# A change to a kernel

A Trainium2 kernel in raw Bass for eight cores. Each change is traced through the code before it is run; then its result is given, and at the end why.

## The inputs

From the reference program:

~~~python
D_MODEL = 1024
BATCH = 1
SEQ = 512
DEPTH = 1
CHUNK = 64
Q_BLOCK = 128
HEAD_DIM = 64
N_HEADS_FOX = D_MODEL // (2 * HEAD_DIM)
N_HEADS_DIFF = D_MODEL // (2 * HEAD_DIM)
FOX_WIDTH = N_HEADS_FOX * HEAD_DIM
DIFF_WIDTH = N_HEADS_DIFF * HEAD_DIM
MIX_WIDTH = FOX_WIDTH + DIFF_WIDTH
DIFF_HALF = HEAD_DIM // 2
IN_PROJ_WIDTH = 3 * FOX_WIDTH + N_HEADS_FOX + 3 * DIFF_WIDTH
REL_BUCKETS = 32
REL_MAX_DIST = 128
PLE_DIM = 256
PEER_HEADS = 8
PEER_N_KEYS = 128
PEER_N_EXPERTS = PEER_N_KEYS * PEER_N_KEYS
PEER_KEY_DIM = 256
PEER_TOPK = 16
PEER_TOKEN_BLOCK = 128
EPS = 1e-6
NEG_INF = -1e30
kernel_name = "fox_diffattn_peer_hybrid_layer"
_drawn_inputs = setup_inputs
def setup_inputs(seed: int = 0) -> dict:
    key = jax.random.key(seed)
    ks = jax.random.split(key, 32)
    nrm = lambda k, shape, scale: jax.random.normal(k, shape, jnp.float32) * scale
    gain = lambda k, shape: 1.0 + 0.1 * jax.random.normal(k, shape, jnp.float32)
    return {
        "x": nrm(ks[0], (BATCH, SEQ, D_MODEL), 1.0),
        "p": nrm(ks[1], (DEPTH, BATCH, SEQ, PLE_DIM), 1.0),
        "mix_norm": gain(ks[2], (DEPTH, D_MODEL)),
        "w_in": nrm(ks[3], (DEPTH, D_MODEL, IN_PROJ_WIDTH), D_MODEL ** -0.5),
        "b_f": 3.0 + 0.5 * jax.random.normal(ks[4], (DEPTH, N_HEADS_FOX), jnp.float32),
        "fox_q_gain": gain(ks[5], (DEPTH, HEAD_DIM)),
        "fox_k_gain": gain(ks[6], (DEPTH, HEAD_DIM)),
        "diff_q_gain": gain(ks[7], (DEPTH, DIFF_HALF)),
        "diff_k_gain": gain(ks[8], (DEPTH, DIFF_HALF)),
        "lambda_q1": nrm(ks[9], (DEPTH, DIFF_HALF), 0.1),
        "lambda_k1": nrm(ks[10], (DEPTH, DIFF_HALF), 0.1),
        "lambda_q2": nrm(ks[11], (DEPTH, DIFF_HALF), 0.1),
        "lambda_k2": nrm(ks[12], (DEPTH, DIFF_HALF), 0.1),
        "diff_sub_gain": gain(ks[13], (DEPTH, HEAD_DIM)),
        "rel_bias_table": nrm(ks[14], (REL_BUCKETS, N_HEADS_DIFF), 0.5),
        "w_out": nrm(ks[15], (DEPTH, MIX_WIDTH, D_MODEL), MIX_WIDTH ** -0.5),
        "peer_norm": gain(ks[16], (DEPTH, D_MODEL)),
        "peer_w_query": nrm(ks[17], (DEPTH, D_MODEL, PEER_HEADS * PEER_KEY_DIM), D_MODEL ** -0.5),
        "peer_sub_keys": nrm(ks[18], (DEPTH, PEER_HEADS, 2, PEER_N_KEYS, PEER_KEY_DIM // 2),
                             (PEER_KEY_DIM // 2) ** -0.5),
        "peer_expert_in": nrm(ks[19], (DEPTH, PEER_N_EXPERTS, D_MODEL), D_MODEL ** -0.5),
        "peer_expert_out": nrm(ks[20], (DEPTH, PEER_N_EXPERTS, D_MODEL), 0.5),
        "ple_norm": gain(ks[21], (DEPTH, D_MODEL)),
        "ple_w_gate": nrm(ks[22], (DEPTH, D_MODEL, D_MODEL), D_MODEL ** -0.5),
        "ple_w_proj": nrm(ks[23], (DEPTH, PLE_DIM, D_MODEL), PLE_DIM ** -0.5),
    }
def setup_inputs(seed=0):
    import zlib
    import numpy as np
    out = dict(_drawn_inputs(seed))
    spreads = {}
    factors = {'lambda_q2': 3.573, 'ple_norm': 3.442}
    for name, (base, spread) in spreads.items():
        noise = np.random.default_rng([zlib.crc32(name.encode()), seed]).standard_normal(out[name].shape)
        drawn = base * np.exp(spread * noise) if base else spread * noise
        out[name] = __import__('jax').numpy.asarray(drawn.astype(out[name].dtype))
    for name, factor in factors.items():
        out[name] = (out[name] * factor).astype(out[name].dtype)
    return out
~~~

## The kernel

This version passes the check below. Parts that the changes do not touch are left out, as marked.

~~~python
from contextlib import ExitStack
import numpy as np
import concourse.bass as bass
from concourse import mybir
ALU = mybir.AluOpType
ACT = mybir.ActivationFunctionType
AX_X = mybir.AxisListType.X
F32 = mybir.dt.float32
F32R = mybir.dt.float32r
U32 = mybir.dt.uint32
CORES = 8
P = 128
SEQ = 512
D = 1024
OWN = SEQ // CORES
# ... lines 16 to 21 left out
TILES = SEQ // P
CHUNKS = D // P
HEAD = 64
HALF = HEAD // 2
HEADS = 8
PAIRS = HEADS // 2
# ... lines 28 to 30 left out
NEAR = MAX_DIST + OWN
# ... lines 32 to 39 left out
STEPS = HEADS // 2
ROUNDS = HEADS // QUARTERS
QUERY_BYTES = CHUNKS * 4 * KEY_DIM * 4
# ... lines 43 to 51 left out
UNITS = TILES + 2 * PAIRS + TILES
K_UNIT = TILES
VD_UNIT = TILES + 2 * PAIRS
BLOCKS = 16
K_BLOCK, VD_BLOCK = 4, 12
RAW_RING, SPLIT_RING = 3, 5
DVE_BLOCKS = (0, 1, 2, 3)
P_RING = 4
LOW_AT = 32
IDENT, MEAN64, MEAN32, SAME, IDENT2, IOTA, TURN = 0, 128, 256, 384, 512, 576, 592
CONST_COLS = 720
def slot(b):
    return (b - BLOCKS) % SPLIT_RING - 1 if (b - BLOCKS) % SPLIT_RING else SPLIT_RING - 1
def layer(nc, x_t, x, x_own_t, x_own, consts, own_masks, rows8, cols, peer_rows, lambdas, b_f, bucket_hot, rel_table,
          w_blocks, w_forget, w_q, w_out, w_query, sub_keys, experts, w_gate, w_proj, p_t, out,
          rel_flat):
    with ExitStack() as whole:
        def sem(name):
            return whole.enter_context(nc.semaphore(name))
        at = [(nc.sbuf_base + 31) // 32 * 32]
        def sb(name, shape, dtype=F32):
            size = int(np.prod(shape[1:])) * 4
            t = nc.alloc_sbuf_tensor_at(name, shape, dtype, offset=at[0])
            at[0] += (size + 31) // 32 * 32
            assert at[0] <= nc.sbuf_usable_end, (name, at[0] - nc.sbuf_usable_end)
            return t
        def sb_at(name, shape, offset, end, dtype=F32):
            size = int(np.prod(shape[1:])) * 4
            assert offset + size <= end, (name, offset + size - end)
            return nc.alloc_sbuf_tensor_at(name, shape, dtype, offset=offset)
# ... lines 82 to 88 stand in the diff
        col = sb("col", [P, 24])
        QF_G, KF_G, QD_G, KD_G, SUB_G = 0, 1, 2, 3, 4
        OWN_G = (8, 16)
        small = sb("small", [P, 76])
# ... lines 93 to 96 left out
        eps, sign = small[:, 64:65], small[:, 65:66]
# ... lines 98 to 100 left out
        inv = sb("inv", [P, 12])
        early_at = at[0]
        w_query0 = sb("w_query0", [P, CHUNKS, 2, 2 * KEY_DIM])
        early_end = at[0]
# ... lines 105 to 111 stand in the diff
        x_dup1 = sb_at("x_dup1", [P, D], sk_at, at[0])
        c_rows = sb_at("c_rows", [P, SEQ], sk_at, at[0], F32R)
        hot_raw = sb_at("hot_raw", [LOW_AT + HEADS, PAIRS * P], early_at + 7 * SEQ * 4, early_end)
        e_rows = sb_at("e_rows", [P, SEQ], early_at + 7 * SEQ * 4, early_end, F32R)
        head_hot = sb_at("head_hot", [P, PAIRS, P], sk_at + SEQ * 4, at[0], F32R)
        own_c = sb_at("own_c", [HEADS, 2, OWN], sk_at + 2 * SEQ * 4, at[0])
        rel_sb = sb_at("rel_sb", [P, REL_COLS // P, HEADS], sk_at + 2 * SEQ * 4 + P * 4, at[0])
        own_forward = sb_at("own_forward", [P, HEADS], sk_at + 2 * SEQ * 4 + P * 8, at[0])
        late_at = at[0]
        nT_hi = sb("nT_hi", [P, CHUNKS, SEQ], F32R)
        nT_lo = sb("nT_lo", [P, CHUNKS, SEQ], F32R)
# ... lines 123 to 126 left out
        near_bias = sb("near_bias", [P, NEAR, HEADS])
# ... lines 128 to 130 left out
        w_f_parts = sb_at("w_f_parts", [P, CHUNKS, P], w_p_at, at[0], F32R)
        gate_at = at[0]
        f_mask = sb("f_mask", [P, SEQ])
        q_hot = sb("q_hot", [P, 2 * PAIRS, P])
        kT = sb("kT", [P, 2, SEQ])
        k_sq_at = at[0]
        k_sq = sb("k_sq", [P, SEQ])
        k_lo = sb_at("k_lo", [P, SEQ], k_sq_at, at[0], F32R)
        k_hi = sb("k_hi", [P, SEQ], F32R)
        mean_hi = sb("mean_hi", [P, 2, P], F32R)
        k_ri = sb("k_ri", [P, SEQ])
# ... lines 142 to 144 left out
        v_sb = sb("v_sb", [P, TILES, FOX_WIDTH])
        p_at = at[0]
        p_sb = sb("p_sb", [P, P_RING, SEQ])
        lam_tmp = sb_at("lam_tmp", [P, 64], p_at, at[0])
        lam_row = sb_at("lam_row", [P, 4 * HALF], p_at + 256, at[0])
        w_f = sb_at("w_f", [P, CHUNKS, HEADS], p_at + 1024, at[0])
        bf = sb_at("bf", [HEADS, 1], p_at + 2048, at[0])
        hot = sb_at("hot", [BUCKETS, REL_COLS], p_at + 2080, at[0])
        table = sb_at("table", [BUCKETS, HEADS], p_at + 2080 + REL_COLS * 4, at[0])
        mean_diag = sb_at("mean_diag", [P, TILES, P], p_at + 3 * SEQ * 4, at[0])
        pT_at = at[0]
        pT = sb("pT", [P, PAIRS, TILES, P])
        q_sq = sb_at("q_sq", [P, 512], pT_at + 2048, at[0])
# ... lines 158 to 164 stand in the diff
        x_raw = sb("x_raw", [P, CHUNKS, X_AT + SEQ])
        x_sb = sb("x_sb", [P, TILES, D])
        wq_sb = sb_at("wq_sb", [P, CHUNKS, D], wide_at, at[0])
        w_o = sb_at("w_o", [P, CHUNKS, D], wide_at, at[0])
        end = at[0]
        at[0] = late_at
        w_query_late = sb("w_query_late", [P, STEPS - 2, CHUNKS, 2, 2 * KEY_DIM])
        turned_ring = sb_at("turned_ring", [P, 2 * (STEPS - 2), 2 * D], late_at, at[0])
        w_g_late = sb("w_g_late", [P, CHUNKS - EARLY_GATES, D])
# ... lines 174 to 180 left out
        at[0] = bias_at - QUERY_BYTES
        w_query1 = sb("w_query1", [P, CHUNKS, 2, 2 * KEY_DIM])
        query_ring = sb_at("query_ring", [P, 2, 2 * D], at[0] - QUERY_BYTES, at[0])
        w_query_of = [w_query0, w_query1] + [w_query_late[:, k] for k in range(STEPS - 2)]
        w_g_first = sb_at("w_g_first", [P, D], bias_at, w_p_at)
        at[0] = gate_at
        w_g_early = sb("w_g_early", [P, EARLY_GATES - 1, D])
        assert at[0] <= v_at
        at[0] = v_at
# ... lines 190 to 221 left out
        small_in, x_in = sem("small_in"), [sem(f"x_in{i}") for i in range(TILES)]
# ... lines 223 to 225 left out
        wquery_in = [sem(f"wquery_in{k}") for k in range(STEPS)]
        sk_in, own_in, wg_in, ple_in = sem("sk_in"), sem("own_in"), sem("wg_in"), sem("ple_in")
        mask_in, late_in = sem("mask_in"), sem("late_in")
        rel_moved, bias_ready = sem("rel_moved"), sem("bias_ready")
        filled, eps_ready = sem("filled"), sem("eps_ready")
        ones_ready = sem("ones_ready")
        x_sq, x_mean, x_ln, x_ri, own_ri = sem("x_sq"), sem("x_mean"), sem("x_ln"), sem("x_ri"), sem("own_ri")
        own_ps = sem("own_ps")
# ... lines 234 to 240 stand in the diff
        f_done, f_step, c_ready, c_moved = sem("f_done"), sem("f_step"), sem("c_ready"), sem("c_moved")
        f_low = sem("f_low")
        rel_ps, rel_out = sem("rel_ps"), sem("rel_out")
        lam_step, lam_exp, scaled = sem("lam_step"), sem("lam_exp"), sem("scaled")
        proj_done, v_out = sem("proj_done"), sem("v_out")
        q_sums = sem("q_sums")
        q_ps, q_step, q_rt, q_turned, q_ready = sem("q_ps"), sem("q_step"), sem("q_rt"), sem("q_turned"), sem("q_ready")
        k_squared, k_mean, k_ln, k_inv, k_ready = (sem("k_squared"), sem("k_mean"), sem("k_ln"), sem("k_inv"),
# ... lines 249 to 251 left out
        s_done, s_far, s_max, s_neg, s_shift = sem("s_done"), sem("s_far"), sem("s_max"), sem("s_neg"), sem("s_shift")
        p_ready, t_inv, diag_ready = sem("p_ready"), sem("t_inv"), sem("diag_ready")
        pT_done, pT_ready, o_done, o_out = sem("pT_done"), sem("pT_ready"), sem("o_done"), sem("o_out")
# ... lines 255 to 269 left out
        gate_ps, gated, lifted, added, stored = sem("gate_ps"), sem("gated"), sem("lifted"), sem("added"), sem("stored")
        OUT_BANKS, MS_BANKS, TURN_BANKS, DUP_BANK, QY_BANKS = (6, 1), (7, 5), (2, 3), 3, (4, 5)
        QYT_BANK, Y_BANKS, GATE_BANKS, PLE_BANK = 6, (7, 4), (0, 1), 6
        S_BANKS, PT_BANK, PROJ_BANK, MEAN_BANK, O_BANK = (0, 1), 2, 4, 6, 7
# ... lines 274 to 282 stand in the diff
        TURNED_ORDER = (0, 2, 4, 6, 1, 3, 5, 7)
        PICKS_FROM = (0, 1, 8) + tuple(range(TOPK, PICKS, TOPK))
        COPY_AT = (14, 18)
# ... lines 286 to 291 left out
        def low_made(engine, b):
            if b in DVE_BLOCKS:
                engine.wait_ge(dve_lo_made, b + 2)
            else:
                engine.wait_ge(lo_made, b - K_BLOCK + 1)
        def slot_free(engine, b):
            if b < K_BLOCK - 1:
                engine.wait_ge(vf_part, b + 1)
            else:
                engine.wait_ge(proj_done, TILES if b < K_BLOCK else K_UNIT + b - K_BLOCK + 1)
        def quarter(r):
            return slice(r * GROUP, (r + 1) * GROUP)
        def columns(r):
            return slice(r * QUARTER_D, (r + 1) * QUARTER_D)
# ... lines 306 to 313 left out
        with nc.Block("layer") as block:
            @block.sync
            def _(sp):
                def load_block(b):
                    if b >= RAW_RING:
                        low_made(sp, b - RAW_RING)
                    sp.dma_start(w_raw[:, b % RAW_RING, :], w_blocks[b]).then_inc(raw_in[b % RAW_RING], 16)
# ... lines 321 to 327 left out
                def load_first_query(first, last):
                    sp.dma_start(w_query0[:, first:last].rearrange("p c s n -> p (c s n)"),
                                 w_query[0][:, first * 4 * KEY_DIM:last * 4 * KEY_DIM]).then_inc(wquery_in[0], 16)
                def load_keys(rnd):
                    half = ROUNDS * QUARTERS * KEYS
                    sp.dma_start(sk[:, rnd].rearrange("p s c n -> p (s c n)"),
                                 sub_keys[:, rnd * half:(rnd + 1) * half]).then_inc(sk_in, 16)
                def load_out_weights(k):
                    sp.dma_start(w_o[:, 2 * k:2 * k + 2, :],
                                 w_out.rearrange("(c p) n -> p c n", p=P)[:, 2 * k:2 * k + 2, :]).then_inc(wo_in[k], 16)
# ... lines 338 to 343 left out
                load_block(1)
# ... lines 345 to 347 left out
                load_block(2)
                load_turned(4, 6, 8)
                load_block(3)
                sp.dma_start(con[:], consts).then_inc(con_in, 16)
                sp.dma_start(fz[:, 5, :], rows8[:, 0:SEQ]).then_inc(small_in, 16)
                sp.dma_start(bf[:], b_f).then_inc(small_in, 16)
                for i in range(TILES):
# ... lines 355 to 357 left out
                for at_row in (0, LOW_AT):
                    sp.dma_start(hot_raw[at_row:at_row + HEADS, :], rows8[:, SEQ:]).then_inc(small_in, 16)
                load_block(K_BLOCK)
# ... lines 361 to 364 left out
                sp.wait_ge(n_lo, CHUNKS)
                sp.wait_ge(n_own_ready, 1)
                for k in range(2):
                    load_query_weights(k)
                load_block(K_BLOCK + 1)
                sp.wait_ge(x_sq, TILES)
# ... lines 371 to 390 stand in the diff
                    if b == K_BLOCK + 8:
                        sp.dma_start(w_p[:], w_proj.rearrange("(c p) n -> p c n", p=P)).then_inc(ple_in, 16)
# ... lines 393 to 410 stand in the diff
                sp.wait_ge(proj_done, UNITS)
                for k in range(2, STEPS):
                    sp.dma_start(w_query_late[:, k - 2].rearrange("p c s n -> p (c s n)"),
                                 w_query[k]).then_inc(wquery_in[k], 16)
# ... lines 415 to 420 left out
            def _(pool):
# ... lines 422 to 424 left out
                nc.gpsimd.memset(q_hot[:], 0.0).then_inc(filled, 1)
                nc.gpsimd.memset(sign[0:OWN], 1.0).then_inc(filled, 1)
# ... lines 427 to 441 left out
                low_part(K_BLOCK)
                pool.wait_ge(con_in, 16)
                nc.gpsimd.tensor_copy(mean_hi[:].rearrange("p m q -> p (m q)"),
                                      con[:, MEAN64:MEAN32 + P]).then_inc(hot_ready, 1)
# ... lines 446 to 448 left out
                pool.wait_ge(hot_ready, 2)
                nc.gpsimd.memset(e_rows[:].bitcast(F32), 0.0).then_inc(e_zero, 1)
                low_part(K_BLOCK + 1)
# ... lines 452 to 462 stand in the diff
                        low_part(b)
                pool.wait_ge(h_ps, 2)
                for j in range(PICKS):
# ... lines 466 to 469 left out
                    elif j >= FIRST_RING:
# ... lines 471 to 482 left out
            def _(pe):
# ... lines 484 to 488 left out
                def value_chunk(c):
                    b, s = c // 2, slice(c % 2 * 512, (c % 2 + 1) * 512)
# ... lines 491 to 496 left out
                    if c < CHUNKS - 1:
                        for i in range(TILES):
                            product(i, nT_hi, hi, c == 0, False)
                        pe.wait_ge(n_lo, c + 1)
                        for i in range(TILES):
# ... lines 502 to 522 left out
                def turn_means():
                    pe.wait_ge(ones_ready, 1)
                    pe.wait_ge(mean_turn, TILES)
# ... lines 526 to 529 left out
                def wide_chunk(u, c):
# ... lines 531 to 542 left out
                    pe.wait_ge(lo_made, b - K_BLOCK + 1)
# ... lines 544 to 549 left out
                    else:
                        i = u % TILES
# ... lines 552 to 557 left out
                def narrow(bank, width, chunks, weight, stationary, n_chunks=CHUNKS, first=0):
                    for c in chunks:
                        for half in range(2):
                            t = nc.tensor.matmul(banks[half * OWN:(half + 1) * OWN, bank, 0:width], stationary(c),
                                                 weight(c, half), start=(c == first), stop=(c == n_chunks - 1))
                    return t
                def key_means(n):
# ... lines 565 to 574 left out
                    nc.tensor.matmul(banks[:, MEAN_BANK, :], mean, k_lo[:], start=False, stop=True).then_inc(k_mean, 1)
                def pair_scores(n):
                    if n < PAIRS:
# ... lines 578 to 581 left out
                        if n == 0:
                            pe.wait_ge(hot_ready, 2)
                            pe.wait_ge(c_moved, 5)
                            pe.wait_ge(q_ready, 6)
                        nc.tensor.matmul(banks[:, S_BANKS[n % 2], :], q_hot[:, n, :], keys, start=True, stop=False)
                        nc.tensor.matmul(banks[:, S_BANKS[n % 2], :], head_hot[:, n, :], c_rows[:], start=False, stop=True).then_inc(s_done, 1)
                        return
                    pe.wait_ge(s_max, score_of(n))
# ... lines 590 to 617 stand in the diff
                    at_col = n * OWN
                    for i in tiles:
                        for g in range(2):
                            s = slice(g * OWN, (g + 1) * OWN)
                            t = nc.tensor.matmul(banks[s, O_BANK, at_col:at_col + OWN],
                                                 v_sb[:, i, m * P + g * HEAD:m * P + (g + 1) * HEAD], pT[:, m, i, s],
                                                 start=(first and i == 0), stop=(i == TILES - 1), skip_group_check=True)
                    if last:
                        t.then_inc(o_done, 1)
                def fox_values(n):
                    pe.wait_ge(pT_ready, n + 1)
                    pe.wait_ge(v_out, TILES)
                    if n == 0:
                        pe.wait_ge(q_ready, 6)
                    times_values(n, range(TILES), True, True)
                def diff_values(i):
                    pe.wait_ge(pT_ready, 2 * PAIRS)
                    pe.wait_ge(v_out, TILES + i + 1)
                    if i == 0:
                        pe.wait_ge(o_out, 1)
                    for n in range(PAIRS, 2 * PAIRS):
                        times_values(n, [i], n == PAIRS, i == TILES - 1 and n == 2 * PAIRS - 1)
                def queries():
# ... lines 641 to 646 left out
                    t.then_inc(q_ps, 1)
                def turn_queries():
# ... lines 649 to 651 left out
                    for j in range(PAIRS):
                        t = nc.tensor.transpose(banks[:, QT_BANK, j * P:(j + 1) * P], q_tok[:, j * P:(j + 1) * P], ident)
# ... lines 654 to 660 left out
                def own_forget():
                    pe.wait_ge(c_ready, 4)
                    nc.tensor.matmul(banks[:, C_BANK, 0:HEADS], own_c[:].rearrange("g a t -> g (a t)"),
                                     con[0:HEADS, IDENT:IDENT + HEADS], start=True, stop=True).then_inc(c_moved, 1)
                    pe.wait_ge(c_moved, 2)
                    nc.tensor.matmul(banks[:, C_BANK, 0:HEADS], con[OWN:P, TURN:TURN + P], own_forward[OWN:P, :],
                                     start=True, stop=True).then_inc(c_moved, 1)
                def own_inverse_rms():
                    pe.wait_ge(con_in, 16)
                    pe.wait_ge(x_ri, 1)
                    nc.tensor.matmul(banks[:, REL_BANK, 0:1], con[OWN:P, TURN:TURN + P], rstd[OWN:P, TILES - 1:TILES],
                                     start=True, stop=True).then_inc(own_ps, 1)
                between = {}
                def after(u, c, step, *args):
                    between.setdefault((u, c), []).append((step, args))
                after(K_UNIT, 1, turn_means)
                after(K_UNIT, 3, own_inverse_rms)
                after(K_UNIT, 7, queries)
                after(K_UNIT, 7, key_means, 0)
                after(K_UNIT + 1, 5, own_forget)
                after(K_UNIT + 2, 1, turn_queries)
                for n in range(2 * PAIRS):
                    u = K_UNIT + n
                    if n:
                        after(u + 1, 3, key_means, n)
                    if n == 0:
                        after(u + 2, 5, pair_scores, n)
                        after(u + 3, 1, turn_weights, n)
                        after(u + 3, 6, fox_values, n)
                    elif n < PAIRS:
                        after(u + 2, 0, pair_scores, n)
                        after(u + 2, 6, turn_weights, n)
# ... lines 693 to 701 stand in the diff
                    forget_chunk(c)
                    if c == 1:
                        distances()
                for u in range(K_UNIT, UNITS):
                    for c in range(CHUNKS):
# ... lines 707 to 709 left out
                def by_quarters(bank, chunks, weight, stationary, first, last, at_col=0, width=QUARTER_D):
                    for c in chunks:
                        for r in range(QUARTERS):
                            t = nc.tensor.matmul(banks[quarter(r), bank, at_col:at_col + width], stationary(c),
                                                 weight(c, r), start=(c == first), stop=(c == last))
                    return t
                def project_out(g, chunks):
                    return by_quarters(OUT_BANKS[g], chunks, lambda c, r: w_o[:, c, columns(r)],
                                       lambda c: oT[:, c, g * GROUP:(g + 1) * GROUP], 0, CHUNKS - 1)
# ... lines 719 to 721 left out
                diff_values(TILES - 1)
# ... lines 723 to 727 left out
                nc.tensor.matmul(banks[:, PROJ_BANK, 0:PAIRS * OWN], con[:, MEAN64:MEAN64 + P],
# ... lines 729 to 735 left out
                def own_mean(k):
                    pe.wait_ge(m_sq, k + 1)
                    nc.tensor.matmul(banks[:, MS_BANKS[k // GROUPS], k:k + 1], con[:, SAME:SAME + P],
                                     own_ssq[:, k:k + 1], start=True, stop=True).then_inc(m_ps, 1)
                def turn_own(k):
                    if k == GROUPS:
                        pe.wait_ge(dup_out, 4)
                    for j in range(2):
                        pe.wait_ge(h_ready, 2 * k + j + 1)
                        if k:
                            pe.wait_ge(own_T, 2 * k + j - 1)
                        nc.tensor.transpose(banks[:, TURN_BANKS[j], 0:P], h[:, k % GROUPS, j * P:(j + 1) * P],
                                            ident).then_inc(own_turned, 1)
                def own_chunk(g, c):
# ... lines 750 to 756 stand in the diff
                    for j in range(2):
                        pe.wait_ge(own_T, 2 * g + j + 1)
                        t = by_quarters(QY_BANKS[k % 2], range(j, CHUNKS, 2),
                                        lambda c, r: w_query_of[2 * rnd + r // 2][:, c, r % 2, :],
                                        lambda c: own_chunk(g, c), 0, CHUNKS - 1)
                    t.then_inc(qy_ps, 1)
                def turn_query(k):
# ... lines 764 to 766 left out
                    for c in range(2):
                        t = nc.tensor.transpose(banks[:, QYT_BANK, c * P:(c + 1) * P],
                                                q_own[:, k % 2, c * P:(c + 1) * P], ident)
                    t.then_inc(qy_turned, 1)
                def query_scores(k):
# ... lines 772 to 775 left out
                    elif k == 1:
                        pe.wait_ge(h_ready, 4)
                    for c in range(2):
                        for r in range(QUARTERS):
                            t = nc.tensor.matmul(banks[quarter(r), S_BANKS[k % 2], c * KEYS:(c + 1) * KEYS],
# ... lines 781 to 783 left out
                def copy_tokens(g, half):
# ... lines 785 to 789 left out
                    for part in range(2):
# ... lines 791 to 793 left out
                        nc.tensor.matmul(banks[:, DUP_BANK, part * QUARTER_D:(part + 1) * QUARTER_D],
                                         con[quarter(r), SAME:SAME + P], n_sb[quarter(r), g, :], start=True,
# ... lines 796 to 863 left out
            def _(act):
# ... lines 865 to 921 left out
                def key_squares(n):
                    act.wait_ge(proj_done, K_UNIT + n + 1)
                    if n:
                        act.wait_ge(k_mean, n)
                    for squares in (k_sq, k_hi):
                        nc.scalar.activation(squares[:], banks[:, PROJ_BANK + n % 2, :], ACT.Square).then_inc(k_squared, 1)
                def key_inverse(n):
                    act.wait_ge(k_mean, n + 1)
# ... lines 930 to 934 left out
                def key_high_rows(n):
                    act.wait_ge(k_ready, n + 1)
                    if n > PAIRS:
                        act.wait_ge(s_done, score_of(n))
                    for g in range(2):
                        s = slice(g * HEAD, (g + 1) * HEAD)
                        nc.scalar.copy(k_parts[s, g, :], kT[s, n % 2, :]).then_inc(k_high_rows, 1)
# ... lines 942 to 962 left out
                act.wait_ge(o_done, PAIRS + 1)
# ... lines 964 to 979 left out
                def query_out(k):
# ... lines 981 to 994 left out
                    nc.scalar.copy(scores[:, k].rearrange("p c n -> p (c n)"),
                                   banks[:, S_BANKS[k % 2], 0:2 * KEYS]).then_inc(sc_out, 1)
# ... lines 997 to 1046 left out
            def _(dve):
# ... lines 1048 to 1052 left out
                def value_out(t, u):
                    dve.wait_ge(proj_done, u + 1)
                    if t == 0:
                        dve.wait_ge(x_ri, 1)
                    if t >= TILES:
                        dve.wait_ge(o_done, PAIRS)
                    bank = PROJ_BANK + u % 2 if t >= TILES else VF_BANKS[t]
                    nc.vector.tensor_scalar(v_sb[:, t % TILES, :], banks[:, bank, :], rstd[:, t % TILES:t % TILES + 1],
                                            None, ALU.mult).then_inc(v_out, 1)
# ... lines 1062 to 1091 left out
                dve.wait_ge(x_sq, TILES)
                nc.vector.tensor_scalar(mean_eps, ssq, 1.0 / D, EPS, ALU.mult, ALU.add).then_inc(x_mean, 1)
# ... lines 1094 to 1103 left out
                dve.wait_ge(e_zero, 1)
# ... lines 1105 to 1113 left out
                nc.vector.tensor_tensor(fz[:, 0, :], banks[0:HEADS, F_BANK, :], fz[:, 3, :], ALU.add).then_inc(f_step, 1)
# ... lines 1115 to 1119 left out
                nc.vector.tensor_scalar(fz[:, 3, :], fz[:, 0, :], bf[:, 0:1], 0.0, ALU.add, ALU.min).then_inc(f_step, 1)
                nc.vector.tensor_scalar(col[:, QF_G:QF_G + 1], col[:, QF_G:QF_G + 1], col[:, KF_G:KF_G + 1],
                                        HEAD ** -0.5, ALU.mult, ALU.mult).then_inc(scaled, 1)
# ... lines 1123 to 1130 left out
                for j in range(2):
                    nc.vector.tensor_reduce(lam[:, j:j + 1], lam_tmp[:, 32 * j:32 * j + 32], AX_X,
                                            ALU.add).then_inc(lam_step, 1)
# ... lines 1134 to 1140 left out
                nc.vector.tensor_tensor_scan(fz[:, 2, :], fz[:, 0, :], fz[:, 3, :], 0.0, ALU.mult,
                                             ALU.add).then_inc(f_step, 1)
# ... lines 1143 to 1149 left out
                for half in range(2):
                    nc.vector.tensor_copy(own_c[:, half, :], fz[:, 2, OWN_AT:SEQ]).then_inc(c_ready, 1)
                dve.wait_ge(c_moved, 1)
                nc.vector.tensor_copy(own_forward[:], banks[:, C_BANK, 0:HEADS]).then_inc(c_moved, 1)
                dve.wait_ge(c_moved, 3)
                for half in range(2):
                    s = slice(half * OWN, (half + 1) * OWN)
                    nc.vector.tensor_copy(c_col[s, :], banks[s, C_BANK, half:HEADS:2]).then_inc(c_moved, 1)
                dve.wait_ge(q_ps, 1)
# ... lines 1159 to 1163 left out
                nc.vector.tensor_reduce(q_ms[0:OWN, 0, 0:8], q_sq[0:OWN].rearrange("p (g d) -> p g d", d=HEAD), AX_X,
                                        ALU.add).then_inc(q_sums, 1)
                nc.vector.tensor_reduce(q_ms[OWN:P, 0, :], q_sq[OWN:P].rearrange("p (g d) -> p g d", d=HALF), AX_X,
                                        ALU.add).then_inc(q_sums, 1)
                dve.wait_ge(q_sums, 2)
                nc.vector.tensor_scalar(q_ms[0:OWN, 1, :].rearrange("p (g a) -> p g a", a=2),
                                        q_ms[0:OWN, 0, 0:8].unsqueeze(2).to_broadcast([OWN, 8, 2]), 1.0 / HEAD, None,
# ... lines 1171 to 1178 left out
                def sign_of_tiles():
# ... lines 1180 to 1182 left out
                    nc.vector.tensor_scalar(sign[OWN:P], lam[OWN:P, 4:5], -LAMBDA_INIT, None,
                                            ALU.add).then_inc(lam_step, 1)
                def spread_queries():
# ... lines 1186 to 1189 left out
                    for g in range(2):
                        s = slice(g * HEAD, (g + 1) * HEAD)
                        nc.vector.tensor_scalar(q_hot[s, 0:PAIRS, g * OWN:(g + 1) * OWN], turned_q[s, :, 0:OWN],
                                                col[s, QF_G:QF_G + 1], None, ALU.mult).then_inc(q_ready, 1)
                    for r in range(4):
                        s, m = slice(r * HALF, (r + 1) * HALF), r % 2
                        nc.vector.tensor_scalar(q_hot[s, PAIRS:, m * OWN:(m + 1) * OWN], turned_q[s, :, OWN:P],
                                                col[s, QD_G:QD_G + 1], None, ALU.mult).then_inc(q_ready, 1)
                def key_norm(n):
                    dve.wait_ge(k_inv, n + 1)
                    if 2 <= n < PAIRS + 2:
                        dve.wait_ge(s_done, n - 1)
                    nc.vector.tensor_tensor(kT[:, n % 2, :], banks[:, PROJ_BANK + n % 2, :], k_ri[:],
                                            ALU.mult).then_inc(k_ready, 1)
                def split_queries(part):
                    dve.wait_ge(q_ready, 6)
                    for g in range(2) if part == 0 else ():
                        s = slice(g * HEAD, (g + 1) * HEAD)
                        nc.vector.tensor_copy(q_high[s, g], q_hot[s, PAIRS:, :]).then_inc(q_parts, 1)
                    if part:
# ... lines 1210 to 1216 stand in the diff
                    for g in range(2):
                        s, other = slice(g * HEAD, (g + 1) * HEAD), slice((1 - g) * HEAD, (2 - g) * HEAD)
                        dve.wait_ge(k_high_rows, 2 * (n - PAIRS) + g + 1)
                        nc.vector.tensor_tensor(k_parts[other, g, :], kT[s, n % 2, :], k_parts[s, g, :].bitcast(F32),
                                                ALU.subtract).then_inc(k_low_rows, 1)
                def score_max(n, g):
                    s = score_of(n, g)
# ... lines 1224 to 1230 stand in the diff
                        dve.wait_ge(bias_ready, n - PAIRS + 1)
                    if not fox_pair:
                        near = near_bias[:, :, 2 * (n - PAIRS) + g]
                        farthest = far_top[:, s % P_RING:s % P_RING + 1]
                        nc.vector.tensor_tensor_reduce(out=p_sb[:, s % P_RING, 0:FAR], in0=banks[:, S_BANKS[g], 0:FAR],
                                                       in1=d_mask[:, 0:FAR], scale=1.0, scalar=LOWEST, op0=ALU.add,
                                                       op1=ALU.max, accum_out=farthest).then_inc(s_far, 1)
                        nc.vector.tensor_tensor_reduce(out=p_sb[:, s % P_RING, FAR:], in0=banks[:, S_BANKS[g], FAR:],
                                                       in1=near, scale=1.0, scalar=LOWEST, op0=ALU.add,
# ... lines 1240 to 1245 left out
                    nc.vector.tensor_tensor_reduce(out=p_sb[:, s % P_RING, :], in0=banks[:, S_BANKS[n % 2], :],
                                                   in1=f_mask[:], scale=1.0, scalar=LOWEST, op0=ALU.add, op1=ALU.max,
                                                   accum_out=top[:, s:s + 1]).then_inc(s_max, 1)
                    dve.wait_ge(s_max, s + 1)
                    nc.vector.tensor_scalar(shift0[:, n:n + 1], top[:, s:s + 1], c_col[:, n:n + 1], -1.0, ALU.add,
                                            ALU.mult).then_inc(s_neg, 1)
                    dve.wait_ge(s_neg, n + 1)
                    nc.vector.tensor_tensor(shift[:, s:s + 1], shift0[:, n:n + 1], c_col[:, n:n + 1],
                                            ALU.add).then_inc(s_shift, 1)
                def weight_diag(n, g):
# ... lines 1256 to 1258 left out
                    dve.wait_ge(p_ready, s + 1)
                    nc.vector.reciprocal(inv[:, s:s + 1], total[:, s:s + 1]).then_inc(t_inv, 1)
                    dve.wait_ge(t_inv, s + 1)
                    if n < PAIRS:
# ... lines 1263 to 1278 stand in the diff
                                          banks[:, O_BANK, 0:PAIRS * OWN]).then_inc(o_out, 1)
                def pair_weights(n):
                    for g in range(tiles_of(n)):
                        score_max(n, g)
                    for g in range(tiles_of(n)):
                        weight_diag(n, g)
# ... lines 1285 to 1288 left out
                key_norm(1)
                pair_weights(0)
                weights_out(0)
                split_queries(0)
# ... lines 1293 to 1310 stand in the diff
                nc.vector.scalar_tensor_tensor(out=oT[:, PAIRS:, :].rearrange("p n t -> p (n t)"),
                                               in0=banks[:, O_BANK, PAIRS * OWN:], scalar=col[:, SUB_G:SUB_G + 1],
                                               in1=o_sq[:].rearrange("p n t -> p (n t)"), op0=ALU.mult,
                                               op1=ALU.mult).then_inc(sub_done, 1)
                def lift(k, bank):
                    for j in range(2):
                        half = h[:, k % GROUPS, j * P:(j + 1) * P]
                        nc.vector.tensor_tensor(half, half, banks[:, bank, j * P:(j + 1) * P],
                                                ALU.add).then_inc(h_ready, 1)
# ... lines 1320 to 1340 left out
                def choose(k):
# ... lines 1342 to 1346 left out
                    def each(op, after=(0, 0)):
                        done = []
                        for c in range(2):
                            if after[c]:
                                dve.wait_ge(top_step, after[c])
# ... lines 1352 to 1354 left out
                    def decode(first, last, side):
# ... lines 1356 to 1372 left out
                        nc.vector.scalar_tensor_tensor(out=idx[:, k * TOPK + first:k * TOPK + last], in0=key[:, 0, 0:n],
                                                       scalar=float(KEYS), in1=key[:, 1, 0:n], op0=ALU.mult,
                                                       op1=ALU.add).then_inc(idx_ready, 1)
                        if k == STEPS - 1:
                            dve.wait_ge(idx_ready, STEPS + 2)
                            for part in range(2):
                                nc.vector.tensor_scalar(idx_parts[:, part:part + 1], idx[:, PICKS - 1:], 2, part,
                                                        ALU.mult, ALU.add).then_inc(idx_ready, 1)
# ... lines 1381 to 1458 left out
                def embedded(g):
# ... lines 1460 to 1463 left out
                    nc.vector.tensor_tensor(res[:, g], gate[:, g], h[:, g], ALU.add).then_inc(added, 1)
# ... lines 1465 to 1513 left out
def kernel(x, p, mix_norm, w_in, b_f, fox_q_gain, fox_k_gain, diff_q_gain, diff_k_gain, lambda_q1,
# ... lines 1515 to 1561 left out
    for core in range(CORES):
# ... lines 1563 to 1565 left out
        arrays = dict(shared, x=rolled, x_t=np.concatenate([gains, rolled.T], axis=1).reshape(CHUNKS, P, X_AT + SEQ),
                      x_own_t=tokens[own][::-1].T.reshape(CHUNKS, P, OWN).transpose(1, 0, 2).reshape(P, -1),
                      x_own=by_quarters(tokens[own][::-1]),
                      own_masks=masks, rows8=rows, p_t=embeds[own][::-1].T)
        in_maps.append({f"in_{name}": np.ascontiguousarray(arrays[name]) for name in _PARTS})
    nc = bacc.Bacc("TRN2", target_bir_lowering=False, num_devices=CORES)
    args = [nc.dram_tensor(f"in_{name}", in_maps[0][f"in_{name}"].shape, F32, kind="ExternalInput").ap()
            for name in _PARTS]
    args.append(nc.dram_tensor("out", (P, HALF_D), F32, kind="ExternalOutput").ap())
    args.append(nc.dram_tensor("rel_flat", (REL_COLS, HEADS), F32).ap())
# ... lines 1576 to 1580 left out
~~~

## The check

Each version is built for the chip and then run in the instruction-level simulator with its race detector on. The run must end, and the outputs must be finite and agree with the reference within bounds. A version can fail by a data race, a semaphore race, a deadlock, NaN or inf, wrong values, a read of memory that it has not written, or a refusal by the build. The simulator fills memory that was never written with NaN and refuses most reads of bytes that still belong to an earlier tile.

## Change 1, to the kernel above

~~~diff
--- before.py
+++ after.py
@@ -82,7 +82,6 @@
         banks = whole.enter_context(nc.psum_tensor("banks", [P, 8, 512], F32))
         con = sb("con", [P, CONST_COLS])
         ident = con[:, IDENT:IDENT + P]
-        ident2 = con[:, IDENT2:IDENT2 + OWN]
         ident4 = con[:, SAME:SAME + GROUP]
         h = sb("h", [P, GROUPS, QUARTER_D])
         peer_row = sb("peer_row", [P, QUARTER_D])
@@ -105,7 +104,7 @@
         fz = sb_at("fz", [HEADS, 6, SEQ], early_at, early_end)
         k_parts = sb_at("k_parts", [P, 2, SEQ], early_at, early_end, F32R)
         q_high = sb_at("q_high", [P, 2, PAIRS, P], early_at + 2 * SEQ * 4, early_end, F32R)
-        q_low = sb_at("q_low", [P, PAIRS, P], early_at + 4 * SEQ * 4, early_end, F32R)
+        q_low = sb_at("q_low", [P, 2, PAIRS, P], early_at + 4 * SEQ * 4, early_end, F32R)
         d_mask = sb_at("d_mask", [P, SEQ], early_at + 6 * SEQ * 4, early_end)
         sk_at = at[0]
         sk = sb("sk", [P, ROUNDS, QUARTERS, 2, KEYS])
@@ -158,7 +157,6 @@
         q_tok = sb_at("q_tok", [P, 512], pT_at + 4096, at[0])
         n_own = sb_at("n_own", [P, CHUNKS, OWN], pT_at + 6144, at[0])
         q_ms = sb_at("q_ms", [P, 4, 16], pT_at, at[0])
-        diag = sb("diag", [P, 2, OWN])
         oT = sb("oT", [P, 2 * PAIRS, OWN])
         o_sq = sb_at("o_sq", [P, PAIRS, OWN], pT_at, at[0])
         wide_at = at[0]
@@ -234,7 +232,7 @@
         mean_turn, mean_rows, row_ri, eps_rows = sem("mean_turn"), sem("mean_rows"), sem("row_ri"), sem("eps_rows")
         n_hi, n_lo, n_own_ready = sem("n_hi"), sem("n_lo"), sem("n_own_ready")
         vf_part, f_abs, warmed = sem("vf_part"), sem("f_abs"), sem("warmed")
-        e_zero = sem("e_zero")
+        e_zero, q_zero, d_in = sem("e_zero"), sem("q_zero"), sem("d_in")
         wf_hi, wf_lo = sem("wf_hi"), sem("wf_lo")
         hi_made, lo_made = sem("hi_made"), sem("lo_made")
         dve_lo_made = sem("dve_lo_made")
@@ -274,9 +272,9 @@
         F_BANK, Q_BANK, C_BANK, QT_BANK = 0, 1, 0, 7
         VF_BANKS, ROW_BANK, REL_BANK = (4, 5, 2, 3), 7, 1
         BLOCKS_BESIDE = {0: (6, 7), 1: (8,), 2: (9,), 3: (10,), 4: (11,), 5: (12, 13), 6: (14, 15)}
-        EARLY_CHUNK = 5
         WARM_UP = 12
-        SCORE_AT, TURN_AT = 4, 1
+        SCORE_AT, TURN_AT = 3, 7
+        BIAS_AT = 3
         LIFT_GROUP, TURN_GROUP, MEAN_GROUP = 2, 3, 4
         EMBED_BEFORE = (PICKS - 7, PICKS - 6)
         GATES_BEFORE = range(PICKS - 5, PICKS - 1)
@@ -371,20 +369,22 @@
                 for k in range(2, 4):
                     load_query_weights(k)
                 load_block(K_BLOCK + 2)
+                load_block(K_BLOCK + 3)
                 sp.dma_start(f_mask[:], own_masks[0]).then_inc(mask_in, 16)
-                sp.dma_start(d_mask[:], own_masks[1]).then_inc(mask_in, 16)
+                load_block(K_BLOCK + 4)
+                sp.wait_ge(q_ps, 1)
+                load_block(K_BLOCK + 5)
                 sp.wait_ge(rel_moved, 16)
                 for half in range(2):
                     windows = bass.AP(rel_flat.tensor, 0, [[HEADS, OWN], [1, NEAR * HEADS]])
                     sp.dma_start(near_bias[half * OWN:(half + 1) * OWN].rearrange("p n g -> p (n g)"),
                                  windows).then_inc(rel_moved, 16)
-                load_block(K_BLOCK + 3)
-                load_block(K_BLOCK + 4)
+                sp.dma_start(d_mask[:], own_masks[1]).then_inc(d_in, 16)
+                load_out_weights(0)
                 for r in range(QUARTERS):
                     sp.dma_start(peer_row[quarter(r)], peer_rows[r].partition_broadcast(GROUP)).then_inc(late_in, 16)
                 sp.dma_start(h[:].rearrange("p g n -> p (g n)"), x_own).then_inc(late_in, 16)
-                sp.wait_ge(q_ps, 1)
-                for b in range(K_BLOCK + 5, BLOCKS):
+                for b in range(K_BLOCK + 6, BLOCKS):
                     load_block(b)
                     if b < K_BLOCK + 9:
                         load_out_weights(b - K_BLOCK - 5)
@@ -393,18 +393,16 @@
                         sp.dma_start(p_sbT[:], p_t.rearrange("(c p) n -> p c n", p=P)).then_inc(ple_in, 16)
                         sp.wait_ge(c_moved, 5)
                         load_keys(1)
-                        load_first_query(EARLY_CHUNK, EARLY_CHUNK + 1)
-                sp.wait_ge(s_done, PAIRS)
-                load_keys(0)
                 low_made(sp, BLOCKS - 1)
                 sp.dma_start(w_query1[:, first_chunks:].rearrange("p c s n -> p (c s n)"),
                              w_query[1][:, first_chunks * 4 * KEY_DIM:]).then_inc(wquery_in[1], 16)
+                sp.wait_ge(k_mean, 2 * PAIRS)
+                load_keys(0)
                 sp.wait_ge(proj_done, VD_UNIT)
                 sp.dma_start(w_query1[:, 0:first_chunks].rearrange("p c s n -> p (c s n)"),
                              w_query[1][:, 0:first_chunks * 4 * KEY_DIM]).then_inc(wquery_in[1], 16)
                 sp.wait_ge(s_max, 3 * PAIRS)
-                load_first_query(0, EARLY_CHUNK)
-                load_first_query(EARLY_CHUNK + 1, CHUNKS)
+                load_first_query(0, CHUNKS)
                 gates = w_gate.rearrange("(c p) n -> p c n", p=P)
                 sp.dma_start(w_g_first[:], gates[:, 0, :]).then_inc(wg_in, 16)
                 sp.dma_start(w_g_early[:], gates[:, 1:EARLY_GATES, :]).then_inc(wg_in, 16)
@@ -452,11 +450,15 @@
                 for n in range(2 * PAIRS):
                     pool.wait_ge(k_squared, 2 * n + 2)
                     nc.gpsimd.tensor_tensor(k_lo[:], k_sq[:], k_hi[:].bitcast(F32), ALU.subtract).then_inc(k_low, 1)
-                    if 1 <= n <= PAIRS:
-                        if n == 1:
+                    if n == 1:
+                        pool.wait_ge(c_moved, 5)
+                        nc.gpsimd.memset(q_low[:].bitcast(F32), 0.0).then_inc(q_zero, 1)
+                    if BIAS_AT <= n < BIAS_AT + PAIRS:
+                        if n == BIAS_AT:
                             pool.wait_ge(rel_moved, 48)
-                            pool.wait_ge(mask_in, 32)
-                        heads = near_bias[:, :, 2 * n - 2:2 * n]
+                            pool.wait_ge(d_in, 16)
+                        m = n - BIAS_AT
+                        heads = near_bias[:, :, 2 * m:2 * m + 2]
                         nc.gpsimd.tensor_tensor(heads, heads, d_mask[:, FAR:].unsqueeze(2).to_broadcast([P, NEAR, 2]),
                                                 ALU.add).then_inc(bias_ready, 1)
                     for b in BLOCKS_BESIDE.get(n, ()):
@@ -590,28 +592,25 @@
                     pe.wait_ge(q_parts, 6)
                     m = n - PAIRS
                     for g in range(2):
-                        s = slice(g * HEAD, (g + 1) * HEAD)
                         pe.wait_ge(k_low_rows, 2 * m + g + 1)
                         nc.tensor.matmul(banks[:, S_BANKS[g], :], q_high[:, g, m, :], k_parts[:, g, :], start=True,
                                          stop=False)
-                        nc.tensor.matmul(banks[:, S_BANKS[g], :], q_low[s, m, :], k_parts[s, g, :], start=False,
+                        nc.tensor.matmul(banks[:, S_BANKS[g], :], q_low[:, g, m, :], k_parts[:, g, :], start=False,
                                          stop=True).then_inc(s_done, 1)
                 def turn_weights(n):
-                    if n >= 2:
+                    if n >= PAIRS:
+                        pe.wait_ge(pT_ready, n)
+                    elif n >= 2:
                         pe.wait_ge(pT_ready, n - 1)
                     else:
                         pe.wait_ge(v_out, TILES)
                     for g in range(tiles_of(n)):
                         s = score_of(n, g)
+                        bank = PT_BANK + (n % 2 if n < PAIRS else g)
                         pe.wait_ge(diag_ready, s + 1)
                         for i in range(TILES):
-                            weights_of = p_sb[:, s % P_RING, i * P:(i + 1) * P]
-                            if n < PAIRS:
-                                t = nc.tensor.transpose(banks[:, PT_BANK + n % 2, i * P:(i + 1) * P], weights_of, ident)
-                            else:
-                                out_at = i * P + g * OWN
-                                t = nc.tensor.matmul(banks[:, PT_BANK + n % 2, out_at:out_at + OWN], weights_of,
-                                                     diag[:, s % 2, :], start=True, stop=True)
+                            t = nc.tensor.transpose(banks[:, bank, i * P:(i + 1) * P], p_sb[:, s % P_RING, i * P:(i + 1) * P],
+                                                    ident)
                         t.then_inc(pT_done, 1)
                 def times_values(n, tiles, first, last):
                     m = n % PAIRS
@@ -693,9 +692,9 @@
                         after(u + 3, 0, fox_values, n)
                     else:
                         after(u + 2, SCORE_AT, pair_scores, n)
-                        after(u + 3, TURN_AT, turn_weights, n)
-                after(VD_UNIT + 2, 5, diff_values, 0)
-                after(VD_UNIT + 3, 0, diff_values, 1)
+                        after(u + 2, TURN_AT, turn_weights, n)
+                after(VD_UNIT + 2, 0, diff_values, 0)
+                after(VD_UNIT + 2, 6, diff_values, 1)
                 after(VD_UNIT + 3, 5, diff_values, 2)
                 for c in range(CHUNKS):
                     value_chunk(c)
@@ -750,7 +749,7 @@
                     return n2T[:, g, c % 2, quarter(c // 2)]
                 def query_step(k):
                     g, rnd = k // ROUNDS, k % ROUNDS
-                    pe.wait_ge(wquery_in[2 * rnd], 16 if rnd else 48)
+                    pe.wait_ge(wquery_in[2 * rnd], 16 if rnd else 64)
                     pe.wait_ge(wquery_in[2 * rnd + 1], 16 if rnd else 32)
                     if k >= 2:
                         pe.wait_ge(qy_out, k - 1)
@@ -1210,7 +1209,8 @@
                         g = part - 1
                         s, other = slice(g * HEAD, (g + 1) * HEAD), slice((1 - g) * HEAD, (2 - g) * HEAD)
                         dve.wait_ge(q_parts, 2)
-                        nc.vector.tensor_tensor(q_low[s], q_hot[s, PAIRS:, :], q_high[s, g].bitcast(F32),
+                        dve.wait_ge(q_zero, 1)
+                        nc.vector.tensor_tensor(q_low[s, g], q_hot[s, PAIRS:, :], q_high[s, g].bitcast(F32),
                                                 ALU.subtract).then_inc(q_parts, 1)
                         nc.vector.tensor_copy(q_high[other, g], q_high[s, g].bitcast(F32)).then_inc(q_parts, 1)
                 def key_low_rows(n):
@@ -1224,7 +1224,7 @@
                     fox_pair = n < PAIRS
                     dve.wait_ge(s_done, s + 1)
                     if s == 0:
-                        dve.wait_ge(mask_in, 32)
+                        dve.wait_ge(mask_in, 16)
                     if s >= P_RING:
                         dve.wait_ge(pT_done, s - P_RING + 1)
                     if not fox_pair and g == 0:
@@ -1263,16 +1263,20 @@
                         nc.vector.tensor_scalar(p_sb[:, s % P_RING, :], p_sb[:, s % P_RING, :], inv[:, s:s + 1], None,
                                                 ALU.mult).then_inc(diag_ready, 1)
                         return
-                    if s >= PAIRS + 2:
-                        dve.wait_ge(pT_done, s - 1)
-                    nc.vector.tensor_scalar(diag[:, s % 2, :], ident2, inv[:, s:s + 1], sign[:], ALU.mult,
-                                            ALU.mult).then_inc(diag_ready, 1)
+                    nc.vector.tensor_scalar(p_sb[:, s % P_RING, :], p_sb[:, s % P_RING, :], inv[:, s:s + 1], sign[:],
+                                            ALU.mult, ALU.mult).then_inc(diag_ready, 1)
                 def weights_out(n):
                     dve.wait_ge(pT_done, score_of(n, tiles_of(n) - 1) + 1)
-                    if n >= PAIRS:
-                        dve.wait_ge(o_done, n - PAIRS + 1)
-                    nc.vector.tensor_copy(pT[:, n % PAIRS].rearrange("p i t -> p (i t)"),
-                                          banks[:, PT_BANK + n % 2, :]).then_inc(pT_ready, 1)
+                    if n < PAIRS:
+                        nc.vector.tensor_copy(pT[:, n].rearrange("p i t -> p (i t)"),
+                                              banks[:, PT_BANK + n % 2, :]).then_inc(pT_ready, 1)
+                        return
+                    dve.wait_ge(o_done, n - PAIRS + 1)
+                    for g in range(2):
+                        turned = banks[:, PT_BANK + g, :].rearrange("p (i a t) -> p i a t", a=2, t=OWN)
+                        t = nc.vector.tensor_tensor(pT[:, n - PAIRS, :, g * OWN:(g + 1) * OWN], turned[:, :, 0],
+                                                    turned[:, :, 1], ALU.add)
+                    t.then_inc(pT_ready, 1)
                 def fox_out():
                     dve.wait_ge(o_done, PAIRS)
                     nc.vector.tensor_copy(oT[:, 0:PAIRS, :].rearrange("p n t -> p (n t)"),
@@ -1293,18 +1297,17 @@
                 for n in range(2, 2 * PAIRS):
                     pair_weights(n - 1)
                     key_norm(n)
-                    if n >= PAIRS:
-                        key_low_rows(n)
                     weights_out(n - 1)
                     if n < PAIRS:
                         split_queries(n - 1)
                     if n == PAIRS + 1:
                         fox_out()
+                    if n >= PAIRS:
+                        key_low_rows(n)
+                pair_weights(2 * PAIRS - 1)
                 value_out(TILES, VD_UNIT)
-                pair_weights(2 * PAIRS - 1)
-                value_out(TILES + 1, VD_UNIT + 1)
                 weights_out(2 * PAIRS - 1)
-                for t in range(2, TILES):
+                for t in range(1, TILES):
                     value_out(TILES + t, VD_UNIT + t)
                 dve.wait_ge(sub_ri, 1)
                 dve.wait_ge(scaled, 3)
~~~

### Trace

1. The diff in order, effects only.
- `ident2` and `diag` go. `q_low` becomes `[P, 2, PAIRS, P]` at `early_at + 4 * SEQ * 4`.
- Semaphores `q_zero` and `d_in` appear. `EARLY_CHUNK` goes, `SCORE_AT, TURN_AT` become 3, 7, and `BIAS_AT` is 3.
- SP: block loads, masks, the `q_ps` wait and the near windows are reordered. `load_out_weights(0)` moves ahead of the loop. The chunk-5 query load goes, keys 0 wait on `k_mean`, and one `load_first_query(0, CHUNKS)` remains.
- Pool: a `q_low` memset at n=1, and bias adds at n=3..6.
- PE: the low product spans all rows, difference weights are turned by transposes into PSUM banks 2 and 3, the `diff_values` places move, and the `wquery_in` wait goes from 48 to 64.
- DVE: `q_low` writes, the `mask_in` threshold, scaled `p_sb`, a two-half add in `weights_out`, and the `key_low_rows` and `value_out` order.

2. Does `q_low` fit? It takes 2*4*128*4 = 4096 bytes, which is two rows of 2048. It covers rows 4 and 5, and `d_mask` begins at row 6. The old chunk-5 load would land on row 5, but that call is removed. `fz` also lives in rows 0..5. The new memset waits `c_moved` 5, whose last increments follow the `own_c` copies from `fz[:, 2, :]` on DVE. Lines 1143-1149 are left out, so other late readers of `fz` cannot be listed. No printed line reads `fz` rows 4 or 5 after that point.

3. Is each byte of `q_low` written before PE reads it? Pool zeroes everything, and DVE waits `q_zero` 1 before writing `q_low[s, g]`. PE waits `q_parts` 6, that is 2 + 2 + 2. For g=0, rows 0..63 hold the low part and rows 64..127 hold zero. Against `k_parts` (high in rows s, low in the others) the product is low*high only. The arithmetic holds.

4. Can Pool's `c_moved` 5 wait close a cycle? Pool at n=1 delays block 8. `c_moved` 5 needs `own_forget` after (K_UNIT+1, 5), which uses block 5, made before the Pool loop. Unit K_UNIT+2 uses block 6, made at n=0. No cycle.

5. SP order. `load_block(8)` needs the low part of block 5, which is made before the loop. The `q_ps` wait needs `queries` after (K_UNIT, 7), hence block 4. `load_block(9)` needs `lo_made` 3 (block 6), which Pool makes after `k_squared` 2. Everything it needs is already loaded. The loop now runs b=10..15 and calls `load_out_weights(1)`, `(2)` and `(3)`. With the early call, four loads remain. The early one overwrites `wq_sb` chunks 0 and 1 after `q_ps` 1, so the query product has finished.

6. Masks and bias. `mask_in` receives only `f_mask`, 16, and DVE waits 16. `d_in` receives 16 and Pool waits 16. Bias m=0 comes at Pool n=3 and m=3 at n=6. DVE wants `bias_ready` 1 in `pair_weights(4)` and 4 in `pair_weights(7)`. Pool n=6 needs `k_squared` 14, which `key_squares(6)` gives ahead of the scores of pair 7. This is satisfiable.

7. Keys 0 overwrite the `c_rows` region. PE issues `pair_scores(3)` at (K_UNIT+5, 0) and `key_means(7)` at (K_UNIT+8, 3). The Trainium skill's "TensorE: Matmul & The Clock Gate" states that matmuls complete in program order, so `k_mean` 8 also covers the last `c_rows` read.

8. Turning pair 4. PE waits `pT_ready` 4, so banks 2 and 3 are both drained. s=4 goes to bank 2 and s=5 to bank 3. DVE waits `pT_done` 6 before reading. `o_done` 1 protects `pT[:, 0]`. The final increment is attached to the second add, on a strict FIFO engine. The next turn waits `pT_ready` 5.

9. Does the DVE order match PE at the first difference pair? DVE iteration 4 runs `weights_out(3)`, served by `turn_weights(3)` at (K_UNIT+5, 6), then `key_low_rows(4)`. PE `pair_scores(4)` comes at (K_UNIT+6, 3). Iteration 5 calls `fox_out`, which needs `o_done` 4 from `fox_values(3)` at (K_UNIT+6, 0). Last trip: `turn_weights(7)` at (VD_UNIT+1, 7) follows its scores at c=3. `value_out(4)` follows `pair_weights(7)`, `value_out(5)` follows `weights_out(7)`, and `diff_values(0)` comes at (VD_UNIT+2, 0). The order advances.

10. Are the operands of the new add legal? `turned[:, :, 0]` and `turned[:, :, 1]` are both views of `banks`, in PSUM. "PSUM — Partial Sum Buffer" says that a VectorE instruction takes at most one tensor input from PSUM, and that with two the second reads as zeros without an error. On the chip the a=1 half, the negatively weighted map, would be lost: finite wrong values. That page states no build refusal for it. Whether the simulator applies the zeros is not printed.

11. The query-weight counts remain. `load_first_query` does one DMA with `.then_inc(wquery_in[0], 16)`. Before the change it was called for (5, 6), (0, 5) and (6, 8), giving 48, which the old wait matched. Now the only call is `load_first_query(0, CHUNKS)`, giving 16. Could another line add to `wquery_in[0]`? The later loop is `for k in range(2, STEPS)` and touches indices 2 and 3. `load_query_weights` appears before and after unchanged. Had it or an omitted line fed this semaphore, the old wait of 48 would not have meant that the three loads were complete. The total is therefore 16.

12. PE in `query_step(0)` has rnd = 0, so `pe.wait_ge(wquery_in[2 * rnd], 16 if rnd else 64)` asks for 64. The value stays at 16. `wquery_in[1]` still gets 32 from its two loads and is not the problem. PE stops there, `qy_ps` never rises, and the query outputs, scores, `choose` and expert lookups behind it wait for ever.

13. Weighing. The wait of 64 against a supply of 16 fails on every schedule, before any output exists to compare. The double PSUM input of step 10 is met earlier in the program, but by the stated rule it gives silent wrong numbers, which would be seen only at the final comparison that the hang prevents. A build refusal of that add is the main alternative. The forecast is a hang at the first query step.

Verdict before the run: it deadlocks (chance of passing: 2 in 100).

### Result

The version was refused by the build.

~~~text
AssertionError: tensor_tensor: in0 and in1 cannot both be in PSUM; an instruction reads at most one non-scalar input from PSUM (copy one to SBUF first)
  line 1579, in kernel: layer(nc, *args)
  line 1045, in layer: @block.vector
  line 1300, in _: weights_out(n - 1)
  line 1277, in weights_out: t = nc.vector.tensor_tensor(pT[:, n - PAIRS, :, g * OWN:(g + 1) * OWN], turned[:, :, 0],
~~~

## Trying a fix

Step 10 found it: `turned[:, :, 0]` and `turned[:, :, 1]` are the message's `in0` and `in1`, both PSUM, at line 1277. One half can pass through `pT` in SBUF, semaphore-ordered. Steps 11 and 12 found the second fault: `wquery_in[0]` reaches 16, not 64.

~~~diff
--- before.py
+++ after.py
@@ -233,5 +233,5 @@
         n_hi, n_lo, n_own_ready = sem("n_hi"), sem("n_lo"), sem("n_own_ready")
         vf_part, f_abs, warmed = sem("vf_part"), sem("f_abs"), sem("warmed")
-        e_zero, q_zero, d_in = sem("e_zero"), sem("q_zero"), sem("d_in")
+        e_zero, q_zero, d_in, pT_half = sem("e_zero"), sem("q_zero"), sem("d_in"), sem("pT_half")
         wf_hi, wf_lo = sem("wf_hi"), sem("wf_lo")
         hi_made, lo_made = sem("hi_made"), sem("lo_made")
@@ -750,5 +750,5 @@
                 def query_step(k):
                     g, rnd = k // ROUNDS, k % ROUNDS
-                    pe.wait_ge(wquery_in[2 * rnd], 16 if rnd else 64)
+                    pe.wait_ge(wquery_in[2 * rnd], 16)
                     pe.wait_ge(wquery_in[2 * rnd + 1], 16 if rnd else 32)
                     if k >= 2:
@@ -1273,9 +1273,14 @@
                         return
                     dve.wait_ge(o_done, n - PAIRS + 1)
+                    m = n - PAIRS
                     for g in range(2):
                         turned = banks[:, PT_BANK + g, :].rearrange("p (i a t) -> p i a t", a=2, t=OWN)
-                        t = nc.vector.tensor_tensor(pT[:, n - PAIRS, :, g * OWN:(g + 1) * OWN], turned[:, :, 0],
-                                                    turned[:, :, 1], ALU.add)
-                    t.then_inc(pT_ready, 1)
+                        nc.vector.tensor_copy(pT[:, m, :, g * OWN:(g + 1) * OWN], turned[:, :, 0]).then_inc(pT_half, 1)
+                    for g in range(2):
+                        turned = banks[:, PT_BANK + g, :].rearrange("p (i a t) -> p i a t", a=2, t=OWN)
+                        both = pT[:, m, :, g * OWN:(g + 1) * OWN]
+                        dve.wait_ge(pT_half, 3 * m + 2 + g)
+                        nc.vector.tensor_tensor(both, both, turned[:, :, 1],
+                                                ALU.add).then_inc(pT_ready if g else pT_half, 1)
                 def fox_out():
                     dve.wait_ge(o_done, PAIRS)
~~~

Each add now reads one PSUM operand and `pT` in SBUF. Per pair `pT_half` gains 3: two copies, then the first add; the waits are 3m+2 and 3m+3, so `pT_ready` covers all four instructions. The query wait of 16 equals its supply. The remaining risks are one more semaphore, left-out readers of `fz` row 4 under the new `q_low` memset, and the reordered schedule. They weigh less than the two known faults. Chance of passing: 82 in 100.

The patched version passed the check.

The run confirms that the patched version builds and passes; it was not run on a chip. The patch cures the double PSUM read and keeps the transposes into two banks. It gives up the single instruction per half, adding two copies per pair. The second add also waits for the first, though their `pT` columns are disjoint. The copied half could have gone through any free SBUF buffer; `pT` is the one the patch chose. No run tested the `wquery_in` hunk alone, so its need rests on the count. Some lines of the SP block are left out, so that count also rests on the old wait of 48 having equalled what its loads supplied.

## Why change 1 failed

The rule that decides the case comes from the message and from the Trainium skill's "PSUM — Partial Sum Buffer": a VectorE instruction takes at most one tensor input from PSUM. Before the change `weights_out` used a `tensor_copy` with one input, and the difference weights were combined by matmuls with `diag`.

The second fault's rule is that a wait must not ask for more than its semaphore can gain. The old three query loads supplied what the old wait asked. No run shows that the unrepaired wait hangs.

On a chip. The build refuses this version, so no program exists and nothing reaches a chip.

The trace in hindsight. Step 10 found the real line and the rule, then drew too little from it: "That page states no build refusal for it." The absence of a stated refusal was taken as a reason to expect silent wrong numbers, although the check names "a refusal by the build" among the ways to fail. Both operands are visibly slices of `banks`, so the break of the rule was certain from the printed code. Step 13 then ranked a runtime hang first and named the refusal only as "the main alternative". A refusal at build comes before any wait is executed, so it should have led.

The count of 16 in step 11 holds on a recount of the printed loads, and the patched version has the wait at 16.

To carry over. When a change adds or alters a VectorE instruction with two tensor inputs, trace both to their memory; a `[P, 1]` pointer scalar does not count. If both are views of PSUM, the one-PSUM-input rule is broken, unless they are inputs of the `MATCH_VALUE_LOAD` + `FIND_INDEX_8` or `MATCH_VALUE_LOAD` + `MATCH_REPLACE_8` pairs, which that page exempts. For `tensor_tensor` the run shows that the builder refuses it, before any semaphore count matters.
